# A change to a kernel

A Trainium2 kernel in raw Bass. Each change is traced through the code before it is run; then its result is given, and at the end why.

## The inputs

From the reference program:

~~~python
D_MODEL = 1024
BATCH = 1
SEQ = 256
DEPTH = 2
N_EVEN = (DEPTH + 1) // 2
N_ODD = DEPTH // 2
EPS = 1e-6
LRU_WIDTH = D_MODEL // 2
LRU_BLOCKS = 8
LRU_BLOCK = LRU_WIDTH // LRU_BLOCKS
CONV_W = 4
LRU_C = 8.0
FOX_HEADS = 8
FOX_HEAD_DIM = (D_MODEL // 2) // FOX_HEADS
FOX_WIDTH = FOX_HEADS * FOX_HEAD_DIM
Q_BLOCK = 128
EVEN_SPLITS = [LRU_WIDTH, 2 * LRU_WIDTH, 2 * LRU_WIDTH + FOX_WIDTH, 2 * LRU_WIDTH + 2 * FOX_WIDTH, 2 * LRU_WIDTH + 3 * FOX_WIDTH]
EVEN_IN = 2 * LRU_WIDTH + 3 * FOX_WIDTH + FOX_HEADS
GLA_HEADS = 4
GLA_DK = (D_MODEL // 2) // GLA_HEADS
GLA_DV = D_MODEL // GLA_HEADS
GLA_RANK = 16
GLA_TAU = 16.0
GLA_CHUNK = 64
GLA_KW = GLA_HEADS * GLA_DK
GLA_VW = GLA_HEADS * GLA_DV
ODD_SPLITS = [GLA_KW, 2 * GLA_KW, 2 * GLA_KW + GLA_VW, 2 * GLA_KW + 2 * GLA_VW]
ODD_IN = 2 * GLA_KW + 2 * GLA_VW + GLA_RANK
D_FF = 2816
N_EXPERTS = 8
TOP_K = 2
D_FF_EXPERT = 3584
N_MIXERS = 4
GROUP_W = D_MODEL // N_MIXERS
HEAD_DIM = 64
FFN_RESID = 0.5
SC_WIDTH = 3
def setup_inputs(seed=0):
    out = dict(first_inputs(seed))
    for name, value in second_inputs(seed + 1).items():
        if name != "x":
            out[name + "_2"] = value
    return out
def setup_inputs(seed=0):
    import zlib
    import numpy as np
    out = dict(_drawn_inputs(seed))
    spreads = {}
    factors = {'ev_ga_b': 8.0,
     'ev_gx_b': 8.0,
     'ev_f_b': 84.68,
     'od_gate_b': 8.159,
     'rk_k_a_2': 32.498,
     'od_head_norm': 2.757}
    for name, (base, spread) in spreads.items():
        noise = np.random.default_rng([zlib.crc32(name.encode()), seed]).standard_normal(out[name].shape)
        drawn = base * np.exp(spread * noise) if base else spread * noise
        out[name] = __import__('jax').numpy.asarray(drawn.astype(out[name].dtype))
    for name, factor in factors.items():
        out[name] = (out[name] * factor).astype(out[name].dtype)
    return out
~~~

## The kernel

This version passes the check below. Parts that the changes do not touch are left out, as marked.

~~~python
import math
from contextlib import ExitStack
import concourse.bass as bass
from concourse import mybir
F32 = mybir.dt.float32
F32R = mybir.dt.float32r
ALU = mybir.AluOpType
ACT = mybir.ActivationFunctionType
AX = mybir.AxisListType
P = 128
S = 256
TT = S // P
D = 1024
KT = D // P
F_DENSE = 2816 // P
NE = 8
GW = 512
GROUPS = 3584 // GW
RING = 6
# ... lines 20 to 45 left out
def build(nc, A, out):
    ctx = ExitStack()
    with ctx:
# ... lines 49 to 76 left out
        EV_FFN = phase("ffn", tiles=F_DENSE, w1=A["ev_ffn_w1"], w3=A["ev_ffn_w3"], w2=A["ev_ffn_w2"])
        OD_PROJ = phase("proj", w=A["od_w_in"][0], cols=OD_COLS)
        OD_OUT = phase("out", w=A["od_w_out"][0])
        MOE = phase("moe", groups=NE * GROUPS, w1=A["od_exp_w1"][0], w3=A["od_exp_w3"][0], w2=A["od_exp_w2"][0])
        HY = []
        for l in range(2):
            f1 = phase("ffn", tiles=F_DENSE, w1=A["ffn1_w_gate_2"][l:l + 1],
                       w3=A["ffn1_w_up_2"][l:l + 1], w2=A["ffn1_w_down_2"][l:l + 1])
            pr = phase("proj", w=A["w_in_2"][l], cols=HY_COLS)
            ou = phase("out", w=A["w_out_2"][l], order=MIX_ORDER)
            f2 = phase("ffn", tiles=F_DENSE, w1=A["ffn2_w_gate_2"][l:l + 1],
                       w3=A["ffn2_w_up_2"][l:l + 1], w2=A["ffn2_w_down_2"][l:l + 1])
# ... lines 89 to 91 left out
        for ph in plan:
# ... lines 93 to 97 left out
        WHI = sb("whi_ring", [P, RING, 1024], F32R)
        WLO = sb("wlo_ring", [P, RING, 1024], F32R)
        XHI = sb("xhi", [P, KT, S], F32R)
        XLO = sb("xlo", [P, KT, S], F32R)
# ... lines 102 to 139 left out
        BANKS = ctx.enter_context(nc.psum_tensor("bank", [P, 8, 512], F32))
        BANK = [BANKS[:, i, :] for i in range(8)]
# ... lines 142 to 145 left out
        names = """hi_ready lo_ready chunk_used bank_free silu_ready hidhi_made
        hid_ready h_ready y_ready ssq_ready root_of_ssq y_ssq y_gained y_mean root_of_y diag_ready tp_ready xhi_ready x_ready ident_ready first_tp first_ready consts_ready cols_tp cols_ready
        loads_done gbc_used dve_order act_order pool_order router_ready msk_ready pos_mm flag_ready
        hng_ready hnh_ready hnl_ready psel_ready first_gath xgh_ready xgl_ready m_silu m_hid m_tp m_hidhi m_hidlo
        aux_mm aux_free yeh_ready yel_ready last_comb d_silu d_hid d_tp d_hidhi d_hidlo
# ... lines 151 to 232 left out
        RTP = [nc.alloc_sbuf_tensor_at(f"rt{part}", [P, KT, NE], F32R, offset=ARENA_AT + 4 * (c.at + i * KT * NE))
               for i, part in enumerate(("hi", "lo"))]
# ... lines 235 to 270 left out
        N_GROUPS = NE * GROUPS
        def m_chunk(G, i):
            return MOE["c0"] + (i if G == 0 else 12 * G - 4 + i)
# ... lines 274 to 307 left out
        G, YSQ = c(2, S), c(2, S)
# ... lines 309 to 324 left out
        def wait(eng, name, n):
            if not isinstance(n, int) or n > 0:
                eng.wait_ge(s[name], n)
        @block.sync
        def _(sp):
            def load(c_, slot, src):
                if not isinstance(c_, int) or c_ >= RING:
                    sp.wait_ge(s["lo_ready"], c_ - RING + 1)
                sp.dma_start(RAW[:, slot, :].rearrange("p (k n) -> p k n", k=src.shape[1]) if src.shape[1] * src.shape[2] == 1024
                             else RAW[:, slot, 0:src.shape[1] * src.shape[2]].rearrange("p (k n) -> p k n", k=src.shape[1]),
                             src).then_inc(raw_full[slot], 16)
            def columns(w, at_, n):
                return w[:, bass.ds(at_, n)].rearrange("(k p) n -> p k n", p=P)
            def rows(w, at_):
                return w[bass.ds(at_, P), :].rearrange("p (k n) -> p k n", k=1)
            sp.dma_start(FIRST_ROWS, vec(A["norm_mix"][0])).then_inc(first_loaded, 16)
            for t in range(TT):
                sp.dma_start(H[:, t, :], A["x"][0, t * P:(t + 1) * P, :]).then_inc(x_loaded[t], 16)
            for ph in plan:
                c0 = ph["c0"]
                if ph["kind"] == "proj":
                    for _, n, pieces in ph["units"]:
                        for i, x, k0, kn in pieces:
                            load(c0 + i, (c0 + i) % RING, columns(ph["w"][k0 * P:(k0 + kn) * P, :], x, n))
                elif ph["kind"] == "out":
                    for i, kt in enumerate(ph.get("order", range(KT))):
                        load(c0 + i, (c0 + i) % RING, rows(ph["w"], kt * P))
                elif ph["kind"] == "moe":
# ... lines 353 to 361 stand in the diff
                            e, g = divmod(G - 1, GROUPS)
                            for j in range(4):
                                c_ = m_chunk(G, (8 if G < N_GROUPS else 0) + j)
                                load(c_, c_ % RING, rows(ph["w2"][e], g * GW + j * P))
                else:
                    F = ph["tiles"]
                    w1, w3 = ph["w1"].rearrange("e k n -> e k n"), ph["w3"]
                    w2 = ph["w2"].rearrange("e f n -> (e f) n")
                    def w13(e, j, c_, slot):
                        for w in (w1, w3):
                            load(c_, slot % RING, columns(w[e], j * P, P))
                            c_, slot = c_ + 1, slot + 1
                    w13(0, 0, c0, c0)
                    w13(0, 1, c0 + 2, c0 + 2)
                    load(c0 + 4, (c0 + 4) % RING, rows(w2, 0))
                    with sp.Fori(1, F // 2) as i:
                        b = c0 + 6 * i - 1
                        w13(0, 2 * i, b, c0 + 5)
                        load(b + 2, (c0 + 7) % RING, rows(w2, (2 * i - 1) * P))
                        w13(0, 2 * i + 1, b + 3, c0 + 8)
                        load(b + 5, (c0 + 10) % RING, rows(w2, (2 * i) * P))
                    load(c0 + 3 * F - 1, (c0 + 3 * F - 1) % RING, rows(w2, (F - 1) * P))
            sp.wait_ge(s["h_ready"], 2 * 11)
            sp.dma_start(out[0].rearrange("(t p) d -> p t d", p=P), H[:, :, :]).then_inc(s["out_done"], 16)
            sp.wait_ge(s["out_done"], 16)
        gbc_list = [A["norm_ffn"][1], A["norm_final"]]
# ... lines 388 to 392 left out
        def _(pool):
# ... lines 394 to 433 left out
            for lv in range(6):
                half = 1 << lv
                nb = P // (2 * half)
# ... lines 437 to 439 left out
                select(part, ALU.is_ge, 0.0, [[-2 * half, nb], [0, half]], 0, 1)
                select(part, ALU.is_ge, 0.0, [[2 * half, nb], [0, half]], half - 1, -1)
            nc.gpsimd.iota(IOTA[:, :], [[1, P]], base=0, channel_multiplier=0,
                           allow_small_or_imprecise_dtypes=True).then_inc(s["consts_ready"], 1)
            for i, g in enumerate(gbc_list):
# ... lines 445 to 482 left out
        def _(pe):
# ... lines 484 to 492 left out
            def unit(ph, u, lo=0, hi=KT, banks=None):
                row, n, pieces = ph["units"][u]
                q = ph["q0"] + u
                if lo == 0:
                    wait(pe, "bank_free", q if banks else q - 1)
                for i, _, k0, kn in pieces:
                    c_ = ph["c0"] + i
                    wh, wl = (w[:, c_ % RING, 0:kn * n].rearrange("p (k n) -> p k n", k=kn) for w in (WHI, WLO))
                    for kt in range(max(k0, lo), min(k0 + kn, hi)):
                        kk = kt - k0
                        if kk == 0:
                            wait(pe, "lo_ready", c_ + 1)
                        x_wait(u == 0, kt)
                        for t in range(TT if row else 1):
                            for a, (w, x) in enumerate(((wh, XHI), (wh, XLO), (wl, XHI))):
                                st, sp_ = (kt == 0 and a == 0), (kt == KT - 1 and a == 2)
                                if row:
                                    last = mm(banks[t] if banks else row_bank(q, n, t), x[:, kt, t * P:(t + 1) * P], w[:, kk, :],
                                              start=st and (n > 256 or t == 0), stop=sp_, skip_group_check=True)
                                else:
                                    last = mm(BANK[q % 2][0:n, 0:S], w[:, kk, :], x[:, kt, :],
                                              start=st, stop=sp_)
                        if kk == kn - 1:
                            last.then_inc(s["chunk_used"], 1)
            def up(c_, slot, q, qb, first, n):
                wait(pe, "bank_free", q - 1)
                for half in range(2):
                    wait(pe, "lo_ready", c_ + half + 1)
                    wh, wl = wslot((slot + half) % RING, KT)
                    for kt in range(KT):
                        if first and half == 0:
                            pe.wait_ge(s["x_ready"], nxt("x_ready"))
                        xh, xl = XHI[:, kt, :], XLO[:, kt, :]
                        for a, (w, x) in enumerate(((wh, xh), (wh, xl), (wl, xh))):
                            last = mm(BANK[qb][:, half * S:half * S + n], w[:, kt, :], x,
                                      start=(kt == 0 and a == 0), stop=(kt == KT - 1 and a == 2))
                    last.then_inc(s["chunk_used"], 1)
            def down(c_, slot, t_, b, banks, start=False, stop=False):
                wait(pe, "lo_ready", c_ + 1)
                wait(pe, "hid_ready", t_ + 1)
                wh, wl = WHI[:, slot % RING, :], WLO[:, slot % RING, :]
                for t, pair in enumerate(banks):
                    for a, (x, w) in enumerate(((HIDHI, wh), (HIDHI, wl), (HIDLO, wh))):
                        for h in range(2):
                            last = mm(pair[h][:, :], x[:, b, t * P:(t + 1) * P], w[:, h * 512:(h + 1) * 512],
                                      start=(start and a == 0), stop=(stop and a == 2), skip_group_check=True)
                    if stop and t < TT - 1:
                        last.then_inc(s["y_ready"], 1)
                last.then_inc(s["chunk_used"], 1)
            def ffn(ph, m=0, T=None, first=True, n=S, banks=YB, start=True):
                T = T or ph["tiles"]
                cs, qs, ts = ph["c0"], ph["q0"], ph["t0"]
                c_, q, t_ = cs + 6 * m, qs + 2 * m, ts + 2 * m
                up(c_, cs, q, qs % 2, first, n)
                up(c_ + 2, cs + 2, q + 1, (qs + 1) % 2, False, n)
                down(c_ + 4, cs + 4, t_, ts % 2, banks, start=start)
                with pe.Fori(0, T // 2 - 1) as i:
                    c_, q, t_ = cs + 6 * m + 6 * i, qs + 2 * m + 2 * i, ts + 2 * m + 2 * i
                    up(c_ + 5, cs + 5, q + 2, qs % 2, False, n)
                    down(c_ + 7, cs + 7, t_ + 1, (ts + 1) % 2, banks)
                    up(c_ + 8, cs + 8, q + 3, (qs + 1) % 2, False, n)
                    down(c_ + 10, cs + 10, t_ + 2, ts % 2, banks)
                c_, t_ = cs + 6 * m, ts + 2 * m
                down(c_ + 3 * T - 1, cs + 3 * T - 1, t_ + T - 1, (ts + T - 1) % 2, banks, stop=True)
            def halves(c_):
                return (WHI[:, c_ % RING, :].rearrange("p (k n) -> p k n", k=2),
                        WLO[:, c_ % RING, :].rearrange("p (k n) -> p k n", k=2))
            def moe_dense():
                def up(c_, slot, prior):
                    if not (isinstance(prior, int) and prior == 0):
                        pe.wait_ge(s["d_hidlo"], 2 * prior)
                    for i in range(8):
# ... lines 565 to 575 stand in the diff
                    for j in range(4):
                        pe.wait_ge(s["lo_ready"], c_ + j + 1)
                        wh, wl = WHI[:, (slot + j) % RING, :], WLO[:, (slot + j) % RING, :]
                        for t in range(TT):
                            for a, (x, w) in enumerate(((DHIDHI, wh), (DHIDHI, wl), (DHIDLO, wh))):
                                for h in range(2):
                                    last = mm(YB[t][h][:, :], x[:, t, j * P:(j + 1) * P], w[:, h * 512:(h + 1) * 512],
                                              start=(start and j == 0 and a == 0), stop=(stop and j == 3 and a == 2),
                                              skip_group_check=True)
                        last.then_inc(s["chunk_used"], 1)
                def turn_hidden(n):
                    pe.wait_ge(s["d_hid"], 2 * n + 2)
                    for t in range(TT):
                        for j in range(4):
                            last = tr(BANK[t][:, j * P:(j + 1) * P], DHID[:, t, j * P:(j + 1) * P], IDENT[:, :])
                        last.then_inc(s["d_tp"], 1)
                for t in range(TT):
                    for last in turn_t(t):
                        if t == TT - 1:
                            last.then_inc(s["m_tp"], 1)
                pe.wait_ge(s["xgl_ready"], KT)
                for G in range(GROUPS):
                    up(m_chunk(G, 0), m_chunk(G, 0), G)
                    if G:
                        pe.wait_ge(s["d_hidlo"], 2 * G)
                        down(m_chunk(G, 8), m_chunk(G, 8), start=(G == 1))
                    turn_hidden(G)
                with pe.Fori(1, NE) as e:
                    for g in range(GROUPS):
                        slot = MOE["c0"] - 4 + 12 * g
                        c_ = slot + 12 * GROUPS * e
                        up(c_, slot, GROUPS * e + g)
                        down(c_ + 8, slot + 8)
                        turn_hidden(GROUPS * e + g)
                pe.wait_ge(s["d_hidlo"], 2 * N_GROUPS)
                down(m_chunk(N_GROUPS, 0), m_chunk(N_GROUPS, 0), stop=True)
            def moe_sparse():
                naux = [0]
                def gather_pair(bank, p, u):
                    src, part = (HNH, HNL)[u // 4], u % 4
                    for q in range(2):
                        kt = 2 * part + q
                        for t in range(TT):
                            last = mm(bank[:, q * S:(q + 1) * S], src[:, t, kt * P:(kt + 1) * P],
                                      PSEL[:, t, 2 * p:2 * p + 2, :].rearrange("p a b -> p (a b)"),
                                      start=(t == 0), stop=(t == TT - 1))
                    return last
                def combine(bank, e, t, h):
                    hs = slice(h * 512, (h + 1) * 512)
                    chosen = PSELT[:, e, t * P:(t + 1) * P]
                    mm(bank[:, :], chosen, YEH[:, hs], start=True, stop=False)
                    return mm(bank[:, :], chosen, YEL[:, hs], start=False, stop=True)
                def aux(G, half):
                    e, g = divmod(G, GROUPS)
                    u = 2 * (g - 1) + half
                    if g in (1, 2) and e == 0:
                        wait(pe, "aux_free", naux[0])
                        for el in range(2):
                            for t in range(TT):
                                last = tr(BANK[7][:, (2 * el + t) * P:(2 * el + t + 1) * P],
                                          PSEL[:, t, 2 * u + el, :].bitcast(F32), IDENT[:, :])
                    elif g in (1, 2):
                        pe.wait_ge(s["aux_free"], naux[0])
                        pe.wait_ge(s["yel_ready"], 2 * e)
                        last = combine(BANK[7], e - 1, u // 2, u % 2)
                    elif g >= 3 and e % 2 == 1 and e < NE - 1:
                        pe.wait_ge(s["aux_free"], naux[0])
                        last = gather_pair(BANK[7], (e + 1) // 2, u - 4)
                    else:
# ... lines 645 to 673 stand in the diff
                    for j in range(4):
                        last = tr(BANK[6][:, j * P:(j + 1) * P], HIDG[:, j * P:(j + 1) * P], IDENT[:, :])
                    last.then_inc(s["m_tp"], 1)
                def down_group(G, first):
                    e, g = divmod(G, GROUPS)
                    pe.wait_ge(s["m_hidlo"], G + 1)
                    if g == 0:
                        wait(pe, "yel_ready", 2 * e)
                    for j in range(4):
                        c_ = first + j
                        pe.wait_ge(s["lo_ready"], c_ + 1)
                        wh, wl = WHI[:, c_ % RING, :], WLO[:, c_ % RING, :]
                        for a, (x, w) in enumerate(((HIDGHI, wh), (HIDGHI, wl), (HIDGLO, wh))):
                            for h in range(2):
                                last = mm(BANK[4 + h][:, :], x[:, j * P:(j + 1) * P], w[:, h * 512:(h + 1) * 512],
                                          start=(g == 0 and j == 0 and a == 0),
                                          stop=(g == GROUPS - 1 and j == 3 and a == 2))
                        last.then_inc(s["chunk_used"], 1)
                pe.wait_ge(s["psel_ready"], 1)
                pe.wait_ge(s["hnh_ready"], TT)
                for u in range(8):
                    if u == 4:
# ... lines 696 to 705 stand in the diff
                down_group(N_GROUPS - 1, m_chunk(N_GROUPS, 0))
                pe.wait_ge(s["yel_ready"], 2 * NE)
                for t in range(TT):
                    for h in range(2):
                        combine(BANK[2 * t + h], NE - 1, t, h).then_inc(s["last_comb"], 1)
            def turn_t(t):
                for b in range(4):
                    for j in range(2):
                        kt = 2 * b + j
                        last = mm(BANK[4 + b][:, (2 * j + t) * P:(2 * j + t + 1) * P],
                                  H[:, t, kt * P:(kt + 1) * P], DIAG[:, t, :], start=True, stop=True)
                    yield last
            def keep_busy(bank, n):
                for _ in range(n):
                    mm(BANK[bank][:, 0:P], IDENT[:, :], IDENT[:, :], start=True, stop=True)
            def turn_norm(after_experts=False):
                bank = 1 if after_experts else 3
                if not after_experts:
                    keep_busy(bank, 10)
                for _ in range(2 if after_experts else 1):
                    pe.wait_ge(s["h_ready"], nxt("h_ready", 2) - 1)
                    keep_busy(bank, 5)
                    pe.wait_ge(s["ssq_ready"], nxt("ssq_ready", 2) - 1)
                    keep_busy(bank, 4)
                turn_tiles()
# ... lines 731 to 736 left out
            def even_mixer(pr, ou):
# ... lines 738 to 779 left out
                def out_part(kt, t):
                    c_ = ou["c0"] + kt
                    if t == 0:
                        wait(pe, "lo_ready", c_ + 1)
                        pe.wait_ge(s["x_ready"], x_at + kt + 1)
                    wh, wl = WHI[:, c_ % RING, :], WLO[:, c_ % RING, :]
                    for a, (x, w) in enumerate(((XHI, wh), (XHI, wl), (XLO, wh))):
# ... lines 787 to 789 left out
                    if t == TT - 1:
                        last.then_inc(s["chunk_used"], 1)
                    elif kt == KT - 1:
                        last.then_inc(s["y_ready"], 1)
                def scores(v):
                    h, t = v // 2, v % 2
                    o, n = 64 * (h % 2), (t + 1) * P
                    wait(pe, "logit_ready", v - 1)
                    wait(pe, "bank_free", pr["q0"] + 12 + 2 * (h // 2))
# ... lines 799 to 802 left out
                def turn_probs(v):
                    t = v % 2
                    pe.wait_ge(s["prob_ready"], v + 1)
                    wait(pe, "probt_copied", v - 1 if v <= 8 else v)
                    bank = BANK[4 + t] if v < 8 else BANK[1]
                    for b in range(t + 1):
                        last = tr(bank[:, b * P:(b + 1) * P], PR[:, t, b * P:(b + 1) * P], IDENT[:, :])
                    last.then_inc(s["probt_ready"], 1)
                def values(v):
# ... lines 812 to 816 left out
                    bank = BANK[6 + h // 2] if v < 8 else BANK[0]
                    for b in range(t + 1):
                        last = mm(bank[o:o + 64, t * P:(t + 1) * P], V[:, b, h * 64:(h + 1) * 64],
                                  PT[:, t, b, :], start=(b == 0), stop=(b == t))
                    last.then_inc(s["pv_ready"], 1)
                    if v % 4 == 3:
                        pe.wait_ge(s["pv_in"], v // 2)
                        for k in range(v - 3, v + 1):
                            o = 64 * (k // 2 % 2)
                            last = mm(bank[o:o + 64, S + k % 2 * P:S + (k % 2 + 1) * P],
# ... lines 827 to 852 left out
            def odd_mixer(pr, ou):
# ... lines 854 to 928 left out
                for kt in range(KT):
# ... lines 930 to 934 left out
                    wait(pe, "lo_ready", c_ + 1)
                    pe.wait_ge(s["x_ready"], x_at + kt + 1)
                    wh, wl = WHI[:, c_ % RING, :], WLO[:, c_ % RING, :]
                    for t in range(TT):
                        for a, (x, w) in enumerate(((XHI, wh), (XHI, wl), (XLO, wh))):
# ... lines 940 to 944 left out
                    last.then_inc(s["chunk_used"], 1)
            def router():
                for kt in range(KT):
                    pe.wait_ge(s["x_ready"], nxt("x_ready"))
                    for a, (w, x) in enumerate(((0, XHI), (1, XHI), (0, XLO))):
# ... lines 950 to 963 left out
            def hybrid(l, pr, ou):
# ... lines 965 to 970 left out
                def spread(bank, r):
                    for t in R(TT):
                        for h in R(4):
                            o, i, _, _ = heads(h)
                            last = mm(bank[o:o + 64, i * S + t * P:i * S + (t + 1) * P],
# ... lines 976 to 985 left out
                for j, (a, b) in enumerate(((0, 32), (32, 64), (64, 128))):
# ... lines 987 to 1112 left out
                for n in R(1, 3):
                    t, ts = chunk(n)
                    for h in R(4):
                        o, i, _, hc = heads(h)
                        last = mm(BANK[(4, 7)[n - 1]][o:o + 64, i * 64:(i + 1) * 64],
                                  UW[ts, t, h, 64:P], RB[ts, t, hc], start=True, stop=True)
                last.then_inc(s["phi_psi_mm"], 1)
                for h in R(4):
                    o, i, _, hc = heads(h)
                    for n in R(3):
                        t, ts = chunk(n)
                        dst = state_at(n, h)
                        mm(dst, RB[ts, t, hc], UW[ts, t, h, 0:64], start=(n < 2 and i == 0), stop=False,
                           skip_group_check=True)
                        last = mm(dst, RK[ts, t, hc], RV[ts, t, hc], start=False, stop=True, skip_group_check=True)
# ... lines 1128 to 1159 left out
                for n in R(1, 4):
                    for h in R(4):
                        o, i, _, _ = heads(h)
                        ts = slice(n * 64, (n + 1) * 64)
                        last = mm(BANK[3][o:o + 64, i * S + n * 64:i * S + (n + 1) * 64], STS[o:o + 64, n - 1, i, :],
                                  G[o:o + 64, i, ts], start=False, stop=True, skip_group_check=True)
# ... lines 1166 to 1172 left out
                for pos, kt in enumerate(MIX_ORDER):
# ... lines 1174 to 1191 left out
                    wait(pe, "lo_ready", c_ + 1)
                    pe.wait_ge(s["mix_ready"], 5 * l + (1, 1, 2, 2, 3, 3, 4, 5)[pos])
                    wh, wl = WHI[:, c_ % RING, :], WLO[:, c_ % RING, :]
                    for t in R(TT):
                        for a, (x, w) in enumerate(((XHI, wh), (XHI, wl), (XLO, wh))):
# ... lines 1197 to 1202 left out
                    last.then_inc(s["chunk_used"], 1)
# ... lines 1204 to 1235 left out
        def _(act):
# ... lines 1237 to 1240 left out
            def split_hi(c_, slot, n=1024):
                if isinstance(c_, int):
                    act.wait_ge(raw_full[slot], 16 * (c_ // RING + 1))
                    wait(act, "chunk_used", c_ - RING + 1)
# ... lines 1245 to 1267 left out
            def ffn(ph, m=0, T=None, n=S):
                T = T or ph["tiles"]
                cs, qs = ph["c0"], ph["q0"]
                def split(k, m_):
# ... lines 1272 to 1274 left out
                    act.wait_ge(s["chunk_used"], cs + k - RING + 1 + 6 * m_)
                    split_hi(None, (cs + k) % RING)
                def silu(t_, m_):
                    act.wait_ge(s["chunk_used"], cs + (3 * t_ + 1 if t_ else 2) + 6 * m_)
# ... lines 1279 to 1299 left out
            def moe_dense():
                def silus(n, used):
                    act.wait_ge(s["chunk_used"], used)
# ... lines 1303 to 1311 left out
                for b in range(4):
                    act.wait_ge(s["m_tp"], b + 1)
                    for j in range(2):
                        kt = 2 * b + j
                        af(XHI[:, kt, :], BANK[4 + b][:, j * S:(j + 1) * S], ACT.Copy, scale=col("norm_ffn1", kt))\
                            .then_inc(s["xgh_ready"], 1)
                top[0] = MOE["c0"] + LEAD
                for G in range(GROUPS):
                    for i in range(12 if G else 8):
                        ahead(m_chunk(G, i))
                        if i == 7:
                            silus(G, m_chunk(G, 7) + 1)
                    turned(G)
                with act.Fori(1, NE) as e:
                    for g in range(GROUPS):
                        first = MOE["c0"] - 4 + 12 * g
                        n = GROUPS * e + g
                        for i in range(12):
                            c_ = first + i + LEAD
                            act.wait_ge(raw_full[c_ % RING], 16 * (c_ // RING + 1) + 16 * (12 * GROUPS // RING) * e)
                            act.wait_ge(s["chunk_used"], c_ - RING + 1 + 12 * GROUPS * e)
                            split_hi(None, c_ % RING)
                            if i == 7:
                                silus(n, first + 8 + 12 * GROUPS * e)
                        turned(n)
                top[0] = m_chunk(N_GROUPS, 0) + LEAD
                for i in range(4):
                    ahead(m_chunk(N_GROUPS, i))
            def moe_sparse():
                naux = [0]
                def aux(G, half):
                    e, g = divmod(G, GROUPS)
                    u = 2 * (g - 1) + half
                    if g in (1, 2):
                        naux[0] += 1
                        if e == 0:
                            act.wait_ge(s["aux_mm"], naux[0])
                            nc.scalar.copy(PSELT[:, 2 * u:2 * u + 2, :],
                                           BANK[7][:, :].rearrange("p (e n) -> p e n", e=2)).then_inc(s["aux_free"], 1)
                    elif g >= 3 and e % 2 == 1 and e < NE - 1:
                        naux[0] += 1
                        if u < 8:
                            act.wait_ge(s["aux_mm"], naux[0])
                            nc.scalar.copy(XG[((e + 1) // 2) % 2][0][:, 2 * (u - 4):2 * (u - 4) + 2, :],
                                           BANK[7][:, :].rearrange("p (k n) -> p k n", k=2))\
                                .then_inc(s["aux_free"], 1)
                def hidden_hi(G):
                    act.wait_ge(s["m_tp"], G + 1)
                    nc.scalar.copy(HIDGHI, BANK[6][:, :]).then_inc(s["m_hidhi"], 1)
# ... lines 1361 to 1374 stand in the diff
                        nc.scalar.copy(YEH[:, h * 512:(h + 1) * 512], BANK[4 + h][:, :]).then_inc(s["yeh_ready"], 1)
                top[0] = MOE["c0"] + LEAD
                for u in range(4):
                    act.wait_ge(s["first_gath"], u + 1)
                    nc.scalar.copy(XG[0][0][:, 2 * u:2 * u + 2, :],
                                   BANK[u][:, :].rearrange("p (k n) -> p k n", k=2)).then_inc(s["xgh_ready"], 1)
                end = MOE["c0"] + 12 * N_GROUPS + LEAD
                for G in range(N_GROUPS):
                    for i in range(12 if G else 8):
                        ahead(m_chunk(G, i), LEAD, end)
                        group(G, i)
                    if G and G % GROUPS == 0:
                        expert_out(G // GROUPS - 1, m_chunk(G, 11) + 1)
                hidden_hi(N_GROUPS - 1)
                for i in range(4):
                    ahead(m_chunk(N_GROUPS, i), LEAD, end)
                expert_out(NE - 1, m_chunk(N_GROUPS, 3) + 1)
            def post(ph):
                for t in range(TT):
                    if t < TT - 1:
                        act.wait_ge(s["y_ready"], ph["y"])
                    else:
                        act.wait_ge(s["chunk_used"], last_chunk(ph) + 1)
                    for h in range(2):
                        if h:
                            act.wait_ge(s["y_gained"], nxt("y_gained", 2) - 1)
# ... lines 1401 to 1405 left out
            def even_mixer(pr, ou):
                c0, q0, oc = pr["c0"], pr["q0"], ou["c0"]
                def evict(u, dst, func, scale=1.0):
                    act.wait_ge(s["chunk_used"], c0 + u + 4)
# ... lines 1410 to 1413 left out
                act.wait_ge(s["chunk_used"], c0 + 5)
# ... lines 1415 to 1450 left out
                def copy(v):
                    t = v % 2
                    act.wait_ge(s["probt_ready"], v + 1)
                    wait(act, "pv_ready", v - 1)
                    bank = BANK[4 + t] if v < 8 else BANK[1]
                    nc.scalar.copy(PT[:, t, 0:t + 1, :], bank[:, 0:(t + 1) * P].rearrange("p (b q) -> p b q", b=t + 1))\
                        .then_inc(s["probt_copied"], 1)
                def exps(v):
                    n = (v % 2 + 1) * P
                    act.wait_ge(s["logit_ready"], v + 1)
                    wait(act, "probt_ready", v - 1)
# ... lines 1462 to 1465 left out
                for v in range(16):
# ... lines 1467 to 1479 left out
                    if v == 7:
                        act.wait_ge(s["chunk_used"], c0 + 21)
# ... lines 1482 to 1502 left out
            def odd_mixer(pr, ou):
                c0, q0, oc = pr["c0"], pr["q0"], ou["c0"]
                def evict(u, dst):
                    act.wait_ge(s["chunk_used"], c0 + u + 1)
                    act.wait_ge(s["bank_free"], q0 + u)
                    nc.scalar.copy(dst, BANK[(q0 + u) % 2][:, 0:S]).then_inc(s["bank_free"], 1)
                def evict_rows(u, banks, dst, func=ACT.Copy):
                    act.wait_ge(s["chunk_used"], c0 + 4 * u - 23)
# ... lines 1511 to 1588 left out
            def hybrid(l, pr, ou):
# ... lines 1590 to 1593 left out
                def evict(u, dst, func=ACT.Copy):
                    act.wait_ge(s["chunk_used"], last_of(u) + 1)
# ... lines 1596 to 1644 left out
                for lv in R(1, 6):
# ... lines 1646 to 1649 left out
                    if lv == 3:
                        act.wait_ge(s["chunk_used"], last_of(11) + 1)
# ... lines 1652 to 1671 left out
                act.wait_ge(s["chunk_used"], last_of(19) + 1)
# ... lines 1673 to 1735 left out
        def _(dve):
# ... lines 1737 to 1744 left out
            def split_lo(slot, n=1024):
                V_.tensor_tensor(WLO[:, slot, 0:n], RAW[:, slot, 0:n], WHI[:, slot, 0:n].bitcast(F32), ALU.subtract)\
                    .then_inc(s["lo_ready"], 1)
# ... lines 1748 to 1772 left out
            def inverse_root(root, at, half, whole):
# ... lines 1774 to 1776 left out
                link(V_.tensor_scalar(c_, h, -half, whole, ALU.mult, ALU.add))
# ... lines 1778 to 1795 left out
            def ffn(ph, m=0, T=None, n=S):
                T = T or ph["tiles"]
                cs, qs, ts = ph["c0"], ph["q0"], ph["t0"]
# ... lines 1799 to 1803 left out
                def hidden(j, m_):
                    qb, b, t_ = (qs + j) % 2, (ts + j) % 2, ts + j + 2 * m_
# ... lines 1806 to 1830 left out
            def moe_dense():
                def hidden(n, gate):
                    for t in range(TT):
                        dve.wait_ge(s["d_silu"], 2 * n + t + 1)
                        V_.scalar_tensor_tensor(DHID[:, t, :], DSIL[:, t, :], gate(t), BANK[2 + t][:, :], ALU.mult,
# ... lines 1836 to 1841 left out
                for kt in range(KT):
                    dve.wait_ge(s["xgh_ready"], 2 * (kt // 2) + 2)
                    V_.scalar_tensor_tensor(XLO[:, kt, :], BANK[4 + kt // 2][:, (kt % 2) * S:(kt % 2 + 1) * S],
                                            col("norm_ffn1", kt), XHI[:, kt, :].bitcast(F32), ALU.mult, ALU.subtract)\
                        .then_inc(s["xgl_ready"], 1)
                top[0] = MOE["c0"] + LEAD
                for G in range(GROUPS):
                    for i in range(12 if G else 8):
                        ahead(m_chunk(G, i))
# ... lines 1851 to 1853 left out
                with dve.Fori(1, NE) as e:
                    for g in range(GROUPS):
                        first = MOE["c0"] - 4 + 12 * g
                        n = GROUPS * e + g
                        for i in range(12):
                            c_ = first + i + LEAD
                            dve.wait_ge(s["hi_ready"], c_ + 1 + 12 * GROUPS * e)
# ... lines 1861 to 1864 left out
                top[0] = m_chunk(N_GROUPS, 0) + LEAD
                for i in range(4):
                    ahead(m_chunk(N_GROUPS, i))
                residual(MOE)
            def moe_sparse():
                naux = [0]
                for u in range(4):
                    dve.wait_ge(s["first_gath"], u + 5)
                    V_.tensor_copy(XG[0][1][:, 2 * u:2 * u + 2, :],
                                   BANK[4 + u][:, :].rearrange("p (k n) -> p k n", k=2)).then_inc(s["xgl_ready"], 1)
                def add_expert(bank, e, t, h):
                    hs = slice(h * 512, (h + 1) * 512)
                    return V_.scalar_tensor_tensor(H[:, t, hs], bank[:, :], GATES[:, t, e:e + 1], H[:, t, hs],
                                                   ALU.mult, ALU.add)
                def aux(G, half):
                    e, g = divmod(G, GROUPS)
                    u = 2 * (g - 1) + half
                    if g in (1, 2):
                        naux[0] += 1
                        if e:
                            dve.wait_ge(s["aux_mm"], naux[0])
                            add_expert(BANK[7], e - 1, u // 2, u % 2).then_inc(s["aux_free"], 1)
                    elif g >= 3 and e % 2 == 1 and e < NE - 1:
                        naux[0] += 1
                        if u >= 8:
                            dve.wait_ge(s["aux_mm"], naux[0])
                            V_.tensor_copy(XG[((e + 1) // 2) % 2][1][:, 2 * (u - 8):2 * (u - 8) + 2, :],
                                           BANK[7][:, :].rearrange("p (k n) -> p k n", k=2))\
                                .then_inc(s["aux_free"], 1)
                def hidden_lo(G):
                    dve.wait_ge(s["m_hidhi"], G + 1)
                    V_.tensor_tensor(HIDGLO, BANK[6][:, :], HIDGHI.bitcast(F32), ALU.subtract)\
                        .then_inc(s["m_hidlo"], 1)
                def group(G, i):
                    if i == 1:
                        aux(G, 0)
                    if i == 3 and G:
# ... lines 1902 to 1908 stand in the diff
                def expert_out(e):
                    for h in range(2):
                        dve.wait_ge(s["yeh_ready"], 2 * e + h + 1)
                        V_.tensor_tensor(YEL[:, h * 512:(h + 1) * 512], BANK[4 + h][:, :],
                                         YEH[:, h * 512:(h + 1) * 512].bitcast(F32), ALU.subtract)\
                            .then_inc(s["yel_ready"], 1)
                top[0] = MOE["c0"] + LEAD
                end = MOE["c0"] + 12 * N_GROUPS + LEAD
                for G in range(N_GROUPS):
                    for i in range(12 if G else 8):
                        ahead(m_chunk(G, i), LEAD, end)
                        group(G, i)
                    if G and G % GROUPS == 0:
                        expert_out(G // GROUPS - 1)
                hidden_lo(N_GROUPS - 1)
                for i in range(4):
                    ahead(m_chunk(N_GROUPS, i), LEAD, end)
                expert_out(NE - 1)
                for t in range(TT):
                    for h in range(2):
                        dve.wait_ge(s["last_comb"], 2 * t + h + 1)
                        last = add_expert(BANK[2 * t + h], NE - 1, t, h)
                    last.then_inc(s["h_ready"], 1)
            def y_wait(ph, t):
                if ph["kind"] != "moe" and t < TT - 1:
                    dve.wait_ge(s["y_ready"], ph["y"])
                else:
                    dve.wait_ge(s["chunk_used"], last_chunk(ph) + 1)
# ... lines 1937 to 1978 left out
            def even_mixer(pr, ou):
                c0, q0, oc = pr["c0"], pr["q0"], ou["c0"]
                def evict(u, dst):
                    ahead(c0 + u + 3)
                    dve.wait_ge(s["chunk_used"], c0 + u + 4)
# ... lines 1984 to 1986 left out
                dve.wait_ge(s["chunk_used"], c0 + 1)
# ... lines 1988 to 2047 left out
                def logits(v):
# ... lines 2049 to 2051 left out
                    wait(dve, "prob_ready", v - 1)
# ... lines 2053 to 2059 left out
                def scaled(p):
                    dve.wait_ge(s["recx_mm"], p + 1)
                    bank = BANK[(6, 7, 0, 0)[p]]
                    link(V_.tensor_copy(PVS[:, p, :], bank[:, S:2 * S]))
                    V_.tensor_tensor(PVS[:, p, :], PVS[:, p, :], bank[:, 0:S], ALU.mult).then_inc(s["pv_in"], 1)
# ... lines 2065 to 2112 left out
            def odd_mixer(pr, ou):
                c0, q0, oc = pr["c0"], pr["q0"], ou["c0"]
                ahead(c0)
                dve.wait_ge(s["chunk_used"], c0 + 1)
# ... lines 2117 to 2161 left out
                for n in range(3):
                    dve.wait_ge(s["upd_ready"], n + 1)
                    wait(dve, "state_ready", n)
# ... lines 2165 to 2274 left out
            def hybrid(l, pr, ou):
# ... lines 2276 to 2279 left out
                def used(u):
                    dve.wait_ge(s["chunk_used"], last_of(u) + 1)
# ... lines 2282 to 2330 left out
                def pair(dst, mask, n):
# ... lines 2332 to 2341 left out
                pair(LT, STRICT64, 0)
# ... lines 2343 to 2347 left out
                pair(AK, STRICT64, 2)
# ... lines 2349 to 2357 left out
                pair(BR, UPPER64, 4)
                dve.wait_ge(s["kk_in"], 2 * l + 2)
                pair(KR, UPPER64, 6)
# ... lines 2361 to 2587 left out
def kernel(**inputs):
# ... lines 2589 to 2599 left out
    for i, (shape, dtype) in enumerate(_OUTS):
# ... lines 2601 to 2606 left out
~~~

## The check

Each version is built for the chip and then run in the instruction-level simulator with its race detector on. The run must end, and the outputs must be finite and agree with the reference within bounds. A version can fail by a data race, a semaphore race, a deadlock, NaN or inf, wrong values, a read of memory that it has not written, or a refusal by the build. The simulator fills memory that was never written with NaN and refuses most reads of bytes that still belong to an earlier tile.

## Change 1, to the kernel above

~~~diff
--- before.py
+++ after.py
@@ -353,9 +353,9 @@
                     for G in range(N_GROUPS + 1):
                         e, g = divmod(G, GROUPS)
                         if G < N_GROUPS:
-                            for a, w in enumerate((ph["w1"], ph["w3"])):
-                                for j in range(4):
-                                    c_ = m_chunk(G, 4 * a + j)
+                            for j in range(4):
+                                for a, w in enumerate((ph["w1"], ph["w3"])):
+                                    c_ = m_chunk(G, 2 * j + a)
                                     src = w[e][2 * j * P:(2 * j + 2) * P, g * GW:(g + 1) * GW]
                                     load(c_, c_ % RING, src.rearrange("(k p) n -> p k n", p=P))
                         if G > 0:
@@ -565,11 +565,11 @@
                         pe.wait_ge(s["lo_ready"], c_ + i + 1)
                         wh, wl = halves(slot + i)
                         for kk in range(2):
-                            kt = 2 * (i % 4) + kk
+                            kt = 2 * (i // 2) + kk
                             for t in range(TT):
                                 ts = slice(t * P, (t + 1) * P)
                                 for a, (x, w) in enumerate(((XHI, wh), (XHI, wl), (XLO, wh))):
-                                    last = mm(BANK[2 * (i // 4) + t][:, :], x[:, kt, ts], w[:, kk, :],
+                                    last = mm(BANK[2 * (i % 2) + t][:, :], x[:, kt, ts], w[:, kk, :],
                                               start=(kt == 0 and a == 0), stop=(kt == KT - 1 and a == 2))
                         last.then_inc(s["chunk_used"], 1)
                 def down(c_, slot, start=False, stop=False):
@@ -645,29 +645,29 @@
                         return
                     last.then_inc(s["aux_mm"], 1)
                     naux[0] += 1
-                def up_half(G, half):
+                def up_quarter(G, j):
                     e = G // GROUPS
                     xh, xl = XG[(e // 2) % 2]
                     slots = slice((e % 2) * P, (e % 2 + 1) * P)
-                    wait(pe, ("m_silu", "m_hid")[half], G - 1)
-                    if G and G % (2 * GROUPS) == 0 and half == 0:
-                        pe.wait_ge(s["aux_free"], naux[0])
-                    bank = BANK[2 * (G % 2) + half]
-                    for j in range(4):
-                        c_ = m_chunk(G, 4 * half + j)
-                        if G == 0 and half == 0:
-                            pe.wait_ge(s["xgh_ready"], j + 1)
-                            pe.wait_ge(s["xgl_ready"], j + 1)
-                        pe.wait_ge(s["lo_ready"], c_ + 1)
-                        wh, wl = halves(c_)
-                        for kk in range(2):
-                            kt = 2 * j + kk
-                            for a, (x, w) in enumerate(((xh, wh), (xh, wl), (xl, wh))):
-                                last = mm(bank[:, :], x[:, kt, slots], w[:, kk, :],
-                                          start=(kt == 0 and a == 0), stop=(kt == KT - 1 and a == 2))
-                        last.then_inc(s["chunk_used"], 1)
-                        if j == 1:
-                            aux(G, half)
+                    if j == 0:
+                        wait(pe, "m_hid", G - 1)
+                        if G and G % (2 * GROUPS) == 0:
+                            pe.wait_ge(s["aux_free"], naux[0])
+                    if G == 0:
+                        pe.wait_ge(s["xgh_ready"], max(j + 1, 2))
+                        pe.wait_ge(s["xgl_ready"], j + 1)
+                    pair = BANK[2 * (G % 2)], BANK[2 * (G % 2) + 1]
+                    c_ = m_chunk(G, 2 * j)
+                    pe.wait_ge(s["lo_ready"], c_ + 2)
+                    (w1h, w1l), (w3h, w3l) = halves(c_), halves(c_ + 1)
+                    for kk in range(2):
+                        kt = 2 * j + kk
+                        for a, (x, w1, w3) in enumerate(((xh, w1h, w3h), (xh, w1l, w3l), (xl, w1h, w3h))):
+                            st, sp_ = (kt == 0 and a == 0), (kt == KT - 1 and a == 2)
+                            gate = mm(pair[0][:, :], x[:, kt, slots], w1[:, kk, :], start=st, stop=sp_)
+                            up_ = mm(pair[1][:, :], x[:, kt, slots], w3[:, kk, :], start=st, stop=sp_)
+                    gate.then_inc(s["chunk_used"], 1)
+                    up_.then_inc(s["chunk_used"], 1)
                 def turn_hidden(G):
                     pe.wait_ge(s["m_hid"], G + 1)
                     wait(pe, "m_hidlo", G)
@@ -696,10 +696,14 @@
                         pe.wait_ge(s["hnl_ready"], TT)
                     gather_pair(BANK[u], 0, u).then_inc(s["first_gath"], 1)
                 for G in range(N_GROUPS):
-                    up_half(G, 0)
+                    up_quarter(G, 0)
+                    aux(G, 0)
+                    up_quarter(G, 1)
                     if G:
                         turn_hidden(G - 1)
-                    up_half(G, 1)
+                    up_quarter(G, 2)
+                    aux(G, 1)
+                    up_quarter(G, 3)
                     if G:
                         down_group(G - 1, m_chunk(G, 8))
                 turn_hidden(N_GROUPS - 1)
@@ -1361,14 +1365,14 @@
                 def group(G, i):
                     if i == 1:
                         aux(G, 0)
-                    if i == 3:
-                        act.wait_ge(s["chunk_used"], m_chunk(G, 3) + 1)
+                    if i == 3 and G:
+                        hidden_hi(G - 1)
+                    if i == 5:
+                        aux(G, 1)
+                    if i == 7:
+                        act.wait_ge(s["chunk_used"], m_chunk(G, 7) + 1)
                         wait(act, "m_hid", G)
                         af(SILG, BANK[2 * (G % 2)][:, :], ACT.Silu).then_inc(s["m_silu"], 1)
-                        if G:
-                            hidden_hi(G - 1)
-                    if i == 5:
-                        aux(G, 1)
                 def expert_out(e, used):
                     act.wait_ge(s["chunk_used"], used)
                     for h in range(2):
@@ -1902,7 +1906,7 @@
                         hidden_lo(G - 1)
                     if i == 5:
                         aux(G, 1)
-                    if i == 7:
+                    if i == (8 if G else 7):
                         dve.wait_ge(s["m_silu"], G + 1)
                         dve.wait_ge(s["chunk_used"], m_chunk(G, 7) + 1)
                         V_.tensor_tensor(HIDG, SILG, BANK[2 * (G % 2) + 1][:, :], ALU.mult).then_inc(s["m_hid"], 1)
~~~

### Trace

1. The hunks, in order.
- Sync loads: the eight up chunks of group G change from w1 in 0..3 and w3 in 4..7 to chunk `2 * j + a`, with a=0 for w1 and a=1 for w3. The `down` chunks stay.
- `moe_dense` `up` on PE: `kt = 2 * (i // 2) + kk`, bank `2 * (i % 2) + t`.
- `moe_sparse` on PE: `up_half` becomes `up_quarter`, which touches banks 2(G%2) and 2(G%2)+1, `m_hid`, `aux_free`, `xgh_ready`, `xgl_ready`, `lo_ready` and `chunk_used`.
- PE main loop: quarter, aux, quarter, turn, quarter, aux, quarter, down.
- ACT `group`: `hidden_hi(G - 1)` stays at i=3, and the silu moves to i=7 with a wait on chunk 7.
- DVE `group`: the product into HIDG moves to i=8 for G>0 and stays at i=7 for G=0.

2. Does every consumer agree with the load order? Chunk 2j+a holds rows 2jP..(2j+2)P of w1 or w3, viewed as k=2. Dense: i=0 gives kt 0,1 in banks 0,1 (w1); i=1 gives kt 0,1 in banks 2,3 (w3); i=5 gives kt 4,5 in banks 2,3; i=7 gives kt 6,7 in banks 2,3. Sparse: `c_ = m_chunk(G, 2 * j)` is w1 and c_+1 is w3, with `kt = 2 * j + kk`. All three agree, and each chunk is named once: 2j+a covers 0..7. Ring slots come from `halves(c_)` and `halves(c_ + 1)`, each taken modulo RING, so a pair that straddles slot 5 and slot 0 is handled.

3. Dense accumulation and readers. Each of banks 0..3 gets one `start` at kt=0, a=0 and one `stop` at kt=7, a=2. They are four separate banks, so no `first_mm` clears another group's bits; the Trainium skill's PSUM page limits that clearing to the written bank. The gate banks are now complete only after chunk 6, not chunk 3. Does ACT read earlier? `silus(G, m_chunk(G, 7) + 1)` in the first expert and `first + 8 + 12 * GROUPS * e` in the loop both already demand all eight chunks. DVE reads banks 2+t only after `d_silu`. The next `up` waits for `d_hidlo` at 2*prior, which follows `d_hid` and `turn_hidden`. The dense path holds.

4. Sparse start, G=0. Quarter 0 overwrites banks 0 and 1, both holding first gathers. ACT evicts BANK[u] for u=0..3 under `xgh_ready`, so `max(j + 1, 2)` covers bank 1. `xgl_ready >= 1` covers the low half of kt 0,1. Quarter 3 waits for 4 and 4, so before G=1 touches banks 2,3 (hi evictions) and 4..7 (lo evictions), all are evicted. `aux(0, *)` has g=0 and returns without using bank 7.

5. Reuse of the bank pair. G=2 writes banks 0,1, last used by G=0. The old first wait was on `m_silu`, with `m_hid` later; now `wait(pe, "m_hid", G - 1)` gives m_hid>=1 before quarter 0. HIDG of group 0 reads bank 1 and waits for `m_silu` at 1, so it follows ACT's read of bank 0 too. For G=1 the value is 0 and is skipped; banks 2,3 were cleared in step 4. For G=55, m_hid>=54 covers group 53. No PE write meets a reader in either bank.

6. Does the silu read a finished gate bank? ACT waits for `chunk_used` at `m_chunk(G, 7) + 1`. Quarter 3 increments once on `gate` and once on `up_`. The TensorE page says MATMULs complete in program order, so that count means both banks are done. After `gate` alone the count is c_+1, which frees only the w1 chunk, and `gate` is the last reader of w1; `up_` is the last reader of w3. Slot releases are correct although the first of the pair comes late.

7. Can the paired release or `lo_ready` at c_+2 deadlock? LEAD is in left-out lines; the dense loop shows ACT at position i splitting chunk i+LEAD after `chunk_used` reaches i+LEAD-5. The pair PE must finish for that wait ends no later than chunk i+LEAD-5. Every such chunk is below i+LEAD, so ACT has already split it. DVE has to follow, and its waits inside a group must not need ACT further on:
- i=1 aux: PE needs chunks 0,1, split before `group(G, 1)`.
- i=3: PE runs quarter 1 (chunks to 3), then `turn_hidden(G - 1)`, which needs m_hid>=G, made by DVE at (G-1, 8). ACT then does `hidden_hi`, and DVE does `hidden_lo`.
- i=5 aux: PE quarter 2 needs chunks to 5.
- i=7 ACT: PE quarter 3 needs chunks to 7, plus m_hid>=G from group G-1.
- i=8 DVE: needs m_silu G+1 from ACT's i=7. ACT gets there without DVE's i=8.

DVE's `ahead` at i=8 needs ACT's split at i=8, which follows ACT's silu and needs at most chunks already used in quarter 3. No cycle appears for any LEAD up to 5. For G=0 there are only eight positions, so i=7 is used on DVE; with i=8 it would never run.

8. Order of `aux`. PE: aux(G,0), turn, aux(G,1). ACT: 1, 3, 5. DVE: 1, 3, 5. These match. At G=8 (e=1, g=1), `combine` waits for yel_ready>=2. `expert_out(0)` runs after G=7's twelve positions and needs chunk_used m_chunk(7,11)+1, from `down_group(6)`, already past on PE. At G=14, `aux_free >= naux[0]` is waited for before quarter 0, so XG[1] is full before expert 2 reads it. At e=3, overwriting XG[0] follows experts 0 and 1 in PE order.

9. Single buffers. SILG(G) is written after m_hid>=G, so its reader is done. HIDG(G) is written after chunk_used m_chunk(G,7)+1, which PE issues after `turn_hidden(G - 1)` read HIDG(G-1). HIDGHI at (G,3) is written after m_tp>=G; PE's `down_group(G - 2)` and the wait `m_hidlo` G-1 precede that. Bank 6 is guarded by the same `m_hidlo` wait.

10. Tail. After G=55, DVE at (55,8) gives m_hid=56; PE does `down_group(54)`, then `turn_hidden(55)` waits for 56. ACT `hidden_hi(55)` waits for m_tp 56, and then the last four chunks run. The final combines overwrite banks 0..3 after yel_ready 16, well after all products.

11. Legality: operands keep their shapes and dtypes, and each product still has one PSUM input (SILG and HIDG are used as before). No `up_half` call remains among the printed lines. The `mm` helper is in left-out lines, but its arguments have the old form.

12. Weighing: no fault emerged. The riskiest new access is quarter 0 writing both banks of a pair at once, closed by `wait(pe, "m_hid", G - 1)` and, for G=0, by `max(j + 1, 2)`. The next riskiest is the silu's later place, closed by moving the HIDG product to i=8. The forecast is that the version passes.

Verdict before the run: it passes the check (chance of passing: 94 in 100).

### Result

The version passed the check. It also gave the right result on a Trainium2 chip.

## Why change 1 passed

A near version failed with a data race:

~~~text
PsumBankConflict: PSUM bank conflict (core 0): PE WRITE(bank) and the earlier Activation READ(bank) both use PSUM bank 1, partitions 0-31, and nothing orders them: the earlier instruction is Activation instruction #321 and engine PE is only synchronized with Activation instructions through #320.
Prior Instruction I-17065 : ACT TensorCopy wait:S[first_gath]>=2 out=[dt.float32r@xg0hi_51_set+512:[[2048, 128], [1, 512]]] in=[dt.float32@bank_set+512:[[4096, 128], [1, 512]]]  update:S[xgh_ready]++1
[cut]
~~~

From that version to this one:

~~~diff
--- before.py
+++ after.py
@@ -655,5 +655,5 @@
                             pe.wait_ge(s["aux_free"], naux[0])
                     if G == 0:
-                        pe.wait_ge(s["xgh_ready"], j + 1)
+                        pe.wait_ge(s["xgh_ready"], max(j + 1, 2))
                         pe.wait_ge(s["xgl_ready"], j + 1)
                     pair = BANK[2 * (G % 2)], BANK[2 * (G % 2) + 1]
~~~

The easiest place to break is quarter 0 of group 0. `up_quarter` writes w1 into `pair[0]` and w3 into `pair[1]` side by side, so banks 0 and 1 are both overwritten at once. Both still hold first gathers, which ACT copies out in the order u=0..3, adding one to `xgh_ready` each time.

`pe.wait_ge(s["xgh_ready"], max(j + 1, 2))` makes quarter 0 wait for two copies. The near version waited for `j + 1`, which is 1 at j=0. Its message fits exactly: the reader waits for `first_gath` at 2, reads BANK[1] and increments `xgh_ready`. It is Activation instruction #321, while PE is synchronized only through #320. PE could then write bank 1 during that read. The message states the pair; the rule that different engines on one bank and quadrant must be ordered is also in the Trainium skill's PSUM page.

Later quarters need no more: by j=3 both counters must reach 4, before group 1 writes banks 2 and 3. From G=2, `wait(pe, "m_hid", G - 1)` covers both banks of the pair, since the product into HIDG reads the up bank after `m_silu`. The silu waits for `m_chunk(G, 7) + 1`, so it reads a finished gate bank.

The trace in hindsight. The forecast was right. Step 4 decided it: it names banks 0 and 1, the gather copies and why the wait must be at least 2. Step 5 closes the later reuse correctly.

Step 12 is false where it says the silu's later place is "closed by moving the HIDG product to i=8". The silu is guarded by `act.wait_ge(s["chunk_used"], m_chunk(G, 7) + 1)`. ACT reaches it without the DVE product of the same group, as step 7 itself says, and group 0 does that product at i=7. Position 7 for later groups is not run.

Step 7 rests on the left-out `ahead` and `LEAD`, and step 11 on the left-out `mm`. The pass settles those doubts for the simulator, and the correct chip result is separate evidence.

To carry over. When a loop that filled one PSUM bank at a time is changed to fill two in alternation, check that the wait before its first write covers the earlier readers of both banks, including one-time users such as a prologue.
